# A change to a kernel

A Trainium2 kernel in raw Bass. Each change is traced through the code before it is run; then its result is given, and at the end why.

## The inputs

From the reference program:

~~~python
D_MODEL = 1024
BATCH = 1
SEQ = 1024
DEPTH = 2
GRID_W = 64
CTX_LEN = 256
N_EVEN = (DEPTH + 1) // 2
N_ODD = DEPTH // 2
EPS = 1e-6
ROPE_BASE = 10000.0
BLOCK = 128
F_GROUPS = 4
F_GROUP_DIM = 128
F_WIDTH = F_GROUPS * F_GROUP_DIM
MLA_HEADS = 8
MLA_NOPE = 64
MLA_ROPE = 32
MLA_V = 64
MLA_Q_RANK = 384
MLA_KV_RANK = 256
MLA_WIDTH = MLA_HEADS * MLA_V
MLA_SCALE = 1.0 / math.sqrt(MLA_NOPE + MLA_ROPE)
EVEN_SPLITS = (F_WIDTH, F_WIDTH, MLA_Q_RANK, MLA_KV_RANK, MLA_ROPE, MLA_WIDTH)
EVEN_IN = sum(EVEN_SPLITS)
KV_COL0 = 2 * F_WIDTH + MLA_Q_RANK
KV_COL1 = KV_COL0 + MLA_KV_RANK + MLA_ROPE
EVEN_OUT = F_WIDTH + MLA_WIDTH
GQA_HEADS = 16
GQA_KV_HEADS = 4
GQA_GROUP = GQA_HEADS // GQA_KV_HEADS
GQA_HEAD_DIM = 64
WINDOW = 128
GQA_Q = GQA_HEADS * GQA_HEAD_DIM
GQA_KV = GQA_KV_HEADS * GQA_HEAD_DIM
GQA_WIDTH = GQA_Q
GQA_SCALE = 1.0 / math.sqrt(GQA_HEAD_DIM)
ODD_SPLITS = (GQA_Q, GQA_KV, GQA_KV, GQA_WIDTH)
ODD_IN = sum(ODD_SPLITS)
N_EVEN_2 = (DEPTH + 1) // 2
def setup_inputs(seed=0):
    out = dict(first_inputs(seed))
    for name, value in second_inputs(seed + 1).items():
        if name != "x":
            out[name + "_2"] = value
    return out
def setup_inputs(seed=0):
    import zlib
    import numpy as np
    out = dict(_drawn_inputs(seed))
    spreads = {}
    factors = {'norm_g': 7.305,
     'e_q_norm': 8.0,
     'e_kv_norm': 8.0,
     'o_sink': 8.0,
     'lru_b_a_2': 64.0,
     'lru_b_x_2': 49.539}
    for name, (base, spread) in spreads.items():
        noise = np.random.default_rng([zlib.crc32(name.encode()), seed]).standard_normal(out[name].shape)
        drawn = base * np.exp(spread * noise) if base else spread * noise
        out[name] = __import__('jax').numpy.asarray(drawn.astype(out[name].dtype))
    for name, factor in factors.items():
        out[name] = (out[name] * factor).astype(out[name].dtype)
    return out
~~~

## The kernel

This version passes the check below. Parts that the changes do not touch are left out, as marked.

~~~python
from contextlib import ExitStack
import math
import numpy as np
import concourse.bass as bass
from concourse import mybir
F32 = mybir.dt.float32
F32R = mybir.dt.float32r
BF16 = mybir.dt.bfloat16
U32 = mybir.dt.uint32
ALU = mybir.AluOpType
ACT = mybir.ActivationFunctionType
AX_X = mybir.AxisListType.X
P = 128
D = 1024
KT = D // P
S = 1024
CTX = 256
NL, NCT = S // P, CTX // P
NT = NL + NCT
# ... lines 20 to 47 left out
CB_ID, CB_CAUSAL, CB_QD, CB_KD, CB_GC = 0, 128, 256, 260, 264
NCB = 266
CS_WIN, CS_STRICT, NCS = 0, 256, 384
TAB = 1024
# ... lines 52 to 103 left out
        self.own, self.ins, self.sem = own, ins, None
    def then_inc(self, sem, n):
        self.ins.then_inc(sem, n)
        self.own.count[sem.name] = self.own.count.get(sem.name, 0) + n
        self.sem, self.at = sem, self.own.count[sem.name]
        return self
# ... lines 110 to 121 left out
def build(nc, A, out):
    with ExitStack() as ctx:
        def sb(name, shape, dt=F32):
            return ctx.enter_context(nc.sbuf_tensor(name, shape, dt))
        def sem(name):
            return ctx.enter_context(nc.semaphore(name))
        PS = ctx.enter_context(nc.psum_tensor("PS", [P, 8 * 512], F32))
        with ExitStack() as twins:
            HT_R, MIXT_R, W_R, WORK_R = [
# ... lines 131 to 133 left out
        HT = sb("HT", [P, KT * COLS])
        MIXT = sb("MIXT", [P, KT, COLS])
        W = sb("W", [P, WS, WSLOT])
        WORK = sb("WORK", [P, 18176])
        BASE = sb("BASE", [P, NCB])
        TABL = sb("TABL", [P, TAB])
        VC = sb("VC", [P, 256])
        MOD = sb("MOD", [P, 2, 24, 2])
        ASC = sb("ASC", [P, 2, KT, 2])
        SM = sb("SM", [P, 96])
        SMX = sb("SMX", [P, 48])
        ONES = sb("ONES", [P, P])
# ... lines 146 to 148 left out
        IDENT = BASE[:, CB_ID:CB_ID + P]
# ... lines 150 to 153 left out
        HTv = HT[:, :].rearrange("p (k c) -> p k c", k=KT)
        def work(off, n):
            return WORK[:, off:off + n]
        XIN = [work(0, 1024), work(1024, 1024)]
        YB = [work(2048, 1024), work(3072, 1024)]
# ... lines 159 to 165 stand in the diff
        MROW = [work(16384, 512), work(16896, 512)]
        SC = work(17408, 256).rearrange("p (k c) -> p k c", k=KT)
# ... lines 168 to 170 left out
        HTR = HT_R[:, :].rearrange("p (k c) -> p k c", k=KT)
# ... lines 172 to 176 left out
        tab_in = sem("tab_in")
        bcast_in = sem("bcast_in")
        w_in = [sem(f"w_in{i}") for i in range(WS)]
        w_used = sem("w_used")
        first_x_in = [sem(f"first_x_in{i}") for i in range(NT)]
# ... lines 182 to 188 stand in the diff
        xn_done = sem("xn_done")
        unit_ready = sem("unit_ready")
        ev = {"act": sem("act_evicted"), "dve": sem("dve_evicted")}
        act_step = sem("act_step")
# ... lines 193 to 204 left out
        lower_ready = sem("lower_ready")
        dve_to_pe = sem("dve_to_pe")
# ... lines 207 to 212 stand in the diff
        stream_out = sem("stream_out")
        w_high = sem("w_high")
# ... lines 215 to 226 left out
        units, by_index, n_by = {}, [], {"act": 0, "dve": 0}
# ... lines 228 to 237 left out
        def open_unit(pe, key, by):
            assert key not in units, key
            bank = ring["next"]
            ring["next"] = (bank + 1) % ring["size"]
            n_by[by] += 1
            bank_is_free(pe, bank)
            units[key] = (len(by_index), by, n_by[by], PS[:, bank * 512:(bank + 1) * 512])
            by_index.append(key)
            last_in_bank[bank] = (by, n_by[by])
            return units[key][3]
        def view(eng, key):
            u, _, _, place = units[key]
            eng.wait_ge(unit_ready, u + 1)
            return place
        def take(eng, key, by):
            assert units[key][1] == by, (key, by)
            return view(eng, key)
        def pe_read(eng, key):
            eng.wait_ge(unit_ready, units[key][0] + 1)
        def landed(eng, *keys):
            for key in keys:
                _, b, n, _ = units[key]
                eng.wait_ge(ev[b], n)
        def rows_by_tile(w, c0, c1):
            return w.rearrange("(k p) n -> p k n", p=P)[:, :, c0:c1]
        mod_w = [A["w_mod"][l] for l in range(2)]
        e_in, e_out = A["e_w_in"][0], A["e_w_out"][0]
        o_in, o_out = A["o_w_in"][0], A["o_w_out"][0]
# ... lines 266 to 274 stand in the diff
                add(f"{name}{n}", rows_by_tile(e_in, c0 + 256 * n, c0 + 256 * n + 256))
        add("fft", A["t_fft"].rearrange("p (k n) -> p k n", k=1))
# ... lines 277 to 285 left out
        for name, c0, n in [("g_kv", 1024, 2), ("g_gate", 1536, 4), ("g_q", 0, 4)]:
# ... lines 287 to 291 left out
        for name, c0 in (("r_gate", 1024), ("s_gate", 3072)):
            for m in range(2):
                add(f"{name}{m}", rows_by_tile(r_in, c0 + 256 * m, c0 + 256 * m + 256))
        for name, c0 in (("r_qk", 0), ("r_v", 512), ("s_q", 1536), ("s_k", 2048), ("s_v", 2560)):
# ... lines 296 to 299 left out
        for name, c0 in (("l_x", 2048), ("l_gate", 2560), ("h_gate", 1536), ("h_f", 512), ("h_i", 1024), ("h_q", 0)):
# ... lines 301 to 368 left out
        E_HIGH = WORK_R[:, 5120:15360].rearrange("p (k c) -> p k c", k=KT)
# ... lines 370 to 403 left out
        split_at = {(b, i): n for n, (b, i) in enumerate(k for k in bounds if k[0])}
        h_early = {1: list(range(NCT)), 2: list(range(NCT, NCT + 4)), 3: list(range(NCT, NCT + 4))}
        h_before, cuts = {}, 0
        for b, i in bounds:
            if b in h_early:
                h_before[b, i] = cuts
# ... lines 410 to 416 stand in the diff
        LATE_MOD = MIXT[:, 4:8, :].rearrange("p k c -> p (k c)")[:, 0:WSLOT].rearrange("p (k n) -> p k n", k=KT)
# ... lines 418 to 442 left out
        mla.P = [work(3840, 1280), work(5120, 1280)]
        mla.RX = work(16896, 512)
        mla.PT = [work(6400, 1280), work(15616, 1280)]
        gqa.P = [HTv[:, 2 * n:2 * n + 2, 512:1152] for n in range(2)]
# ... lines 447 to 481 left out
        VG = work(5120, 2560).rearrange("p (t n) -> p t n", t=NT)
# ... lines 483 to 547 left out
        def _(pe):
            mm = nc.tensor.matmul
# ... lines 550 to 554 left out
            def end_chunk(name):
                assert chunk_at[name] == used[0], name
                used[0] += 1
                pe.sem_inc(w_used, 1)
            def finish_unit(ins):
                ins.then_inc(unit_ready, 1)
# ... lines 561 to 580 left out
            def h_split(b, i):
                if b == 0:
                    return pe.wait_ge(first_low, 6)
# ... lines 584 to 594 left out
            def split_n(b, key, i, name, by):
                bank = open_unit(pe, key, by)
                width = high_of(name).shape[2]
                h_split(b, i)
                for k in range(KT):
                    slab_split(name, k)
                    c = i * P
                    last = three_passes(bank[:, 0:width], (h_tile_part(b, i, k), HTR[:, k, c:c + P]),
                                        (high_of(name)[:, k, :], low_of(name)[:, k, :]), k)
                finish_unit(last)
            def first_t(key, name, f, g, by):
                bank = open_unit(pe, key, by)
                c0, c1 = TG[g]
                for k in range(KT):
                    pe.wait_ge(first_low, 2 * g + k // 4 + 1)
# ... lines 610 to 630 left out
            def mod_columns(l, m):
                landed(pe, ("mod", l, m))
                bank = open_unit(pe, ("modt", l, m), "dve")
                for f in range(4):
                    last = mm(bank[:, 2 * f:2 * f + 2], MROW[m % 2][:, f * P:(f + 1) * P], ROW_SUM, start=True, stop=True)
                finish_unit(last)
            def late_mod(name, u):
                if (name, u) in late_mod_after:
                    n = late_mod_after[name, u]
                    pe.wait_ge(mod_in, 16 * (n + 1))
# ... lines 641 to 652 stand in the diff
                x = XN[n % 2]
                for half in range(2):
                    transposes(("xt", b, i, half), [x[:, (4 * half + q) * P:(4 * half + q + 1) * P] for q in range(4)],
# ... lines 656 to 665 stand in the diff
                        bank = open_unit(pe, ("y", b, i, half), "dve" if b < 3 else "act")
                        c = slice(i * P, (i + 1) * P)
                        for k in range(KT):
                            if n == 0:
                                slab_split(f"{name}{half}", k)
                            high, low = HTR[:, k, c], MIXT_R[:, k, c]
                            wh, wl = high_of(f"{name}{half}")[:, k, :], low_of(f"{name}{half}")[:, k, :]
                            mm(bank, high, wh, start=k == 0, stop=False)
                            mm(bank, low, wh, start=False, stop=False)
                            last = mm(bank, high, wl, start=False, stop=k == KT - 1)
                        if i == tiles[-1]:
                            done_with(last, f"{name}{half}")
                            pe.wait_ge(w_used, used[0])
                            pe.sem_inc(unit_ready, 1)
                        else:
                            finish_unit(last)
                    if n == 0 and behind:
                        behind()
                    if n >= 2 and b < 4:
                        x_transposes(b, tiles[n - 2])
                if b < 4:
                    x_transposes(b, tiles[-2])
                    first()
                    x_transposes(b, tiles[-1])
# ... lines 690 to 732 left out
            for i in range(NT):
                x_transposes(0, i)
                if i in mod_after:
                    name = f"mod0_{mod_after[i]}"
                    mod_rows(0, mod_after[i], weights(pe, name))
                    pe.wait_ge(unit_ready, len(by_index))
# ... lines 739 to 745 stand in the diff
                        for r in range(2):
# ... lines 747 to 749 left out
                    pe.wait_ge(unit_ready, len(by_index))
# ... lines 751 to 780 left out
            pe.wait_ge(unit_ready, len(by_index))
# ... lines 782 to 789 left out
            pe.wait_ge(unit_ready, len(by_index))
# ... lines 791 to 803 left out
            pe.wait_ge(unit_ready, len(by_index))
# ... lines 805 to 818 left out
            pe.wait_ge(unit_ready, len(by_index))
# ... lines 820 to 822 left out
            def mla_q(t):
                for half in range(2):
                    project_n(("qn", t, half), t, wqb, 384 * half, 384 * half + 384, "dve", k_rows=3, src=QAT)
                if t == NT - 1:
                    pe.wait_ge(unit_ready, len(by_index))
# ... lines 828 to 854 left out
                landed(pe, ("rt", "mla", t, 0))
# ... lines 856 to 873 stand in the diff
                    for r in range(2):
                        split_t(1, ("g_gate", 2 * n + r, c0), f"g_gate{n}", r, g, "act")
                pe.wait_ge(unit_ready, len(by_index))
                end_chunk(f"g_gate{n}")
# ... lines 878 to 881 left out
            for n in range(4):
# ... lines 883 to 887 left out
                pe.wait_ge(unit_ready, len(by_index))
# ... lines 889 to 933 left out
            def gqa_values(p):
# ... lines 935 to 938 left out
                tiles = list(range(NCT)) + [NCT + kt for kt in range(lo, hi)]
# ... lines 940 to 955 left out
            for p in range(len(pairs) + 2):
# ... lines 957 to 961 left out
                    gqa_scale(p // 8 - 1)
# ... lines 963 to 969 stand in the diff
            set_ring(pe, BANKS)
# ... lines 971 to 975 left out
            for n in range(4):
# ... lines 977 to 979 left out
                pe.wait_ge(unit_ready, len(by_index))
# ... lines 981 to 1020 left out
            pe.wait_ge(unit_ready, len(by_index))
            end_chunk("r_qk")
            end_chunk("r_v")
            for name in ("s_q", "s_k"):
# ... lines 1025 to 1027 left out
                pe.wait_ge(unit_ready, len(by_index))
# ... lines 1029 to 1031 left out
            pe.wait_ge(unit_ready, len(by_index))
# ... lines 1033 to 1108 left out
            for n, name in enumerate(("l_x", "l_gate", "h_gate", "h_f", "h_i", "h_q")):
                for half_n in range(2):
                    if name == "h_i":
                        h_tiles(half_n)
                        pe.wait_ge(unit_ready, len(by_index))
# ... lines 1114 to 1126 left out
                    pe.wait_ge(unit_ready, len(by_index))
# ... lines 1128 to 1182 left out
        def _(act):
# ... lines 1184 to 1186 left out
            def link(ins):
                ins.then_inc(act_step, 1)
            def from_dve():
                got[0] += 1
                act.wait_ge(to_act, got[0])
            def give(ins):
                ins.then_inc(to_dve, 1)
# ... lines 1194 to 1213 left out
            f(SC[:, :, 1], VC[:, VA["c_ctx"]:VA["c_ctx"] + KT], ACT.Silu).then_inc(silu_ready, 1)
# ... lines 1215 to 1222 left out
            def x_evict(b, i):
                c = slice(i * P, (i + 1) * P)
                bank = take(act, ("xt", b, i, 0), "act")
                if b == 0:
                    f(HTv[:, 0:4, c], heads4(bank), ACT.Copy).then_inc(ev["act"], 1)
                    return
                for q in range(4):
                    if b < 2:
                        j = 0 if i >= NCT else 1
                        ins = f(HTv[:, q, c], bank[:, q * P:(q + 1) * P], ACT.Identity,
                                scale=ASC[:, b, q, j:j + 1], bias=MOD[:, b, q, j:j + 1])
                    else:
                        p = VB["pre"] + 8 * (b - 2) + q
                        ins = f(HTv[:, q, c], bank[:, q * P:(q + 1) * P], ACT.Copy, scale=VC[:, p:p + 1])
                ins.then_inc(ev["act"], 1)
            def y_rows(b, i):
                n = bound_at[b, i]
                for half in range(2):
                    bank = take(act, ("y", b, i, half), "act")
                    f(JUNK_OF[b][:, 0:512], bank, ACT.Square, accum_out=SM[:, 4 + half:5 + half])
                    f(YB[n % 2][:, half * 512:(half + 1) * 512], bank, ACT.Copy).then_inc(ev["act"], 1)
                from_dve()
                give(f(SM[:, 7:8], SM[:, 6:7], ACT.Sqrt, scale=1.0 / D, bias=EPSC[:, :]))
            def split_high(name, slab=None):
                high, was = split[name]
                if was is not None:
                    act.wait_ge(w_used, chunk_at[was] + 1)
                w = weights(act, name)
                m = slab_step[name]
                for k in range(0, KT, m):
                    if slab is None or slab == k:
                        f(high[:, k:k + m, :], w[:, k:k + m, :], ACT.Copy).then_inc(w_high, 1)
            def h_split_high(b, i):
                landed(act, ("xt", b, i, 0), ("xt", b, i, 1))
                for ks, high in h_cuts(b, i):
                    f(high, HTv[:, ks, i * P:(i + 1) * P], ACT.Copy).then_inc(h_high, 1)
            def high_parts(i):
                c = slice(i * P, (i + 1) * P)
                f(HTR[:, :, c], MIXT[:, :, c], ACT.Copy).then_inc(mix_high, 1)
            def boundary(b, first=None):
                tiles = [i for bb, i in bounds if bb == b]
                if b:
                    act.wait_ge(layer_done, closes[b])
                if b in (1, 3, 4):
                    high_parts(tiles[0])
# ... lines 1268 to 1273 stand in the diff
                            landed(act, ("rt", "gqa", tiles[n + 2] - NCT, 0), ("rt", "gqa", tiles[n + 2] - NCT, 1))
                        high_parts(tiles[n + 2])
# ... lines 1276 to 1281 left out
                    if n >= 2 and b < 4:
                        x_evict(b, tiles[n - 2])
                    if n >= 3 and b in h_early and tiles[n - 3] in h_early[b]:
                        h_split_high(b, tiles[n - 3])
                    if n == 6 and b in first_half:
                        split_high(first_half[b])
# ... lines 1288 to 1294 stand in the diff
                        first()
                    x_evict(b, tiles[-1])
                    if b == 3:
                        pe_read(act, ("xt", b, tiles[-1], 1))
                        for i in late[:-1]:
# ... lines 1300 to 1307 left out
            def copy_unit(key, dst, n, rows=P):
                bank = take(act, key, "act")
                f(dst, bank[0:rows, 0:n] if len(dst.shape) == 2 else bank[0:rows, 0:n].rearrange("p (h c) -> p h c", h=dst.shape[1]),
                  ACT.Copy).then_inc(ev["act"], 1)
# ... lines 1312 to 1328 left out
            def softmax(att, scale):
                def run(j):
                    from_dve()
                    t, h = att.jobs[j]
                    n = n_keys(att, t)
                    f(att.P[j % 2][:, 0:n], score_at(att, j)[:, 0:n], ACT.Exp, bias=NEG_MAX[:, h:h + 1], scale=scale,
# ... lines 1335 to 1351 stand in the diff
                    if g == 1 and u + 1 < len(e_halves):
                        split_high(e_halves[u + 1])
# ... lines 1354 to 1361 left out
            for n, (tag, ka) in enumerate([("l", k) for k in range(NL)] + [("c", k) for k in range(NCT)]):
# ... lines 1363 to 1365 left out
                for gp in range(2):
                    bank = take(act, ("fp", tag, ka, gp), "act")
                    f(FP[n % 2][:, 2 * gp:2 * gp + 2, :, :], bank.rearrange("p (g r c) -> p g r c", g=2, r=2), ACT.Copy).then_inc(ev["act"], 1)
# ... lines 1369 to 1382 left out
            for n in range(NT + 1):
                if n < NT:
                    row_rms(("kva", n), M_KVR, n, 1)
                if n:
# ... lines 1387 to 1390 left out
                    f(KPT[64:96, c], bank[64:96, 256:384], ACT.Copy).then_inc(ev["act"], 1)
            for h in range(1, MH, 2):
                for c0, c1 in TG:
                    copy_unit(("kt", h, c0), KT1[0:64, h, c0:c1], c1 - c0, rows=64)
            for t in range(1, NT, 2):
                copy_unit(("vm", t), VM[:, t, :], 512)
            def mla_qt(t):
                for half in range(2):
# ... lines 1399 to 1415 stand in the diff
                        bank = take(act, ("g_gate", 2 * n + r, c0), "act")
                        f(MIXT[:, 2 * n + r, c0:c1], bank, ACT.Silu).then_inc(ev["act"], 1)
                    if g == 0:
                        split_high(("g_gate2", "g_gate3", "g_q0", "g_q1")[n])
# ... lines 1420 to 1488 left out
            for name, dst, scale in (("s_q", SQT, S_SCALE), ("s_k", SKT, 1.0)):
                split_high("s_k" if name == "s_q" else "s_v")
                for c0, c1 in TGL:
                    for q in (1, 3):
                        bank = take(act, (name, q, c0), "act")
                        f(dst[:, q, c0 - CTX:c1 - CTX], bank, ACT.Copy, scale=scale).then_inc(ev["act"], 1)
# ... lines 1495 to 1563 left out
            def by_tiles(name, dst, q, g, c0):
                bank = take(act, (name, q, c0), "act")
                f(dst[:, 4 * g:4 * g + 4, q, :], bank.rearrange("p (t c) -> p t c", t=4), ACT.Copy).then_inc(ev["act"], 1)
# ... lines 1567 to 1620 left out
        def _(dve):
            class v:
                order = InOrder(dve, dve_step)
# ... lines 1624 to 1633 left out
            def link(ins):
                ins.then_inc(dve_step, 1)
# ... lines 1636 to 1638 left out
            def give(ins):
                ins.then_inc(to_act, 1)
# ... lines 1641 to 1647 left out
            v.tensor_copy(ID_BF, IDENT)
            v.tensor_copy(WIN_BF, STAGE[:, CS_WIN:CS_WIN + 2 * P])
            link(v.tensor_copy(STRICT_BF, STAGE[:, CS_STRICT:CS_STRICT + P]))
            bank = take(dve, "vc", "dve")
            v.tensor_copy(VC[:, 0:NVA], bank[:, 0:NVA])
# ... lines 1653 to 1662 stand in the diff
                bank = take(dve, ("modt", l, m), "dve")
                b0 = VA["b_mod"] + 24 * l + 4 * m
                v.tensor_tensor(MOD[:, l, 4 * m:4 * m + 4, :], bank[:, 0:8].rearrange("p (m j) -> p m j", j=2),
                                VC[:, b0:b0 + 4].unsqueeze(2).to_broadcast([P, 4, 2]), ALU.add).then_inc(ev["dve"], 1)
            def scales(l):
                landed(dve, ("modt", l, 3))
                g0 = VA["norm_g"] + 8 * l
                return v.scalar_tensor_tensor(ASC[:, l, :, :], MOD[:, l, 8:16, :], 1.0,
                                              VC[:, g0:g0 + 8].unsqueeze(2).to_broadcast([P, 8, 2]), ALU.add, ALU.mult)
            def late_mod(name, u):
                if (name, u) in late_mod_after:
# ... lines 1674 to 1687 stand in the diff
                for n in range(KT // m):
                    if slab is not None and slab != n:
                        continue
                    ks = slice(m * n, m * n + m)
                    dve.wait_ge(w_high, slabs_before[name] + n + 1)
                    v.tensor_tensor(low_of(name)[:, ks, :], w[:, ks, :], high_of(name)[:, ks, :], ALU.subtract).then_inc(w_low, 1)
            def h_split_low(b, i):
                c = slice(i * P, (i + 1) * P)
                for n, (ks, high) in enumerate(h_cuts(b, i)):
                    dve.wait_ge(h_high, h_before[b, i] + n + 1)
                    v.tensor_tensor(HTR[:, ks, c], HTv[:, ks, c], high, ALU.subtract).then_inc(h_low, 1)
# ... lines 1699 to 1708 left out
            def x_evict(b, i):
                c = slice(i * P, (i + 1) * P)
                bank = take(dve, ("xt", b, i, 1), "dve")
                if b == 0:
                    v.tensor_copy(HTv[:, 4:8, c], heads4(bank)).then_inc(ev["dve"], 1)
                    return
                for q in range(4):
                    if b < 2:
                        j = 0 if i >= NCT else 1
                        ins = v.tensor_scalar(HTv[:, 4 + q, c], bank[:, q * P:(q + 1) * P], ASC[:, b, 4 + q, j:j + 1],
                                              MOD[:, b, 4 + q, j:j + 1], ALU.mult, ALU.add)
                    else:
                        p = VB["pre"] + 8 * (b - 2) + 4 + q
                        ins = v.tensor_scalar(HTv[:, 4 + q, c], bank[:, q * P:(q + 1) * P], VC[:, p:p + 1], None, ALU.mult)
                ins.then_inc(ev["dve"], 1)
            def low_parts(b, i):
                c = slice(i * P, (i + 1) * P)
                dve.wait_ge(mix_high, split_at[b, i] + 1)
# ... lines 1727 to 1737 stand in the diff
                if b in (1, 3, 4):
                    low_parts(b, tiles[0])
                    for half in range(2):
                        split_low(f"{out_chunks[b]}{half}")
                    low_parts(b, tiles[1])
                for k, i in enumerate(tiles):
                    if b and k + 2 < len(tiles):
                        low_parts(b, tiles[k + 2])
                    n = bound_at[b, i]
                    x = XIN[n % 2]
# ... lines 1748 to 1753 stand in the diff
                            v.tensor_tensor(YB[n % 2][:, c], bank, g[:, c], ALU.mult).then_inc(ev["dve"], 1)
                        if k == 0 and behind:
# ... lines 1756 to 1779 left out
                    if k >= 3 and b in h_early and tiles[k - 3] in h_early[b]:
                        h_split_low(b, tiles[k - 3])
                    if k == 6 and b in first_half:
                        split_low(first_half[b])
                if b < 4:
# ... lines 1785 to 1795 stand in the diff
                    if b:
                        h_split_low(b, tiles[-1])
            def copy_unit(key, dst, n, rows=P):
                bank = take(dve, key, "dve")
                v.tensor_copy(dst, bank[0:rows, 0:n]).then_inc(ev["dve"], 1)
# ... lines 1801 to 1808 left out
            def attention(att, stat, prep, mix0, col0):
                J = len(att.jobs)
                for j in range(att.steps):
# ... lines 1812 to 1815 left out
                    if 0 <= jj < J and jj % 2:
# ... lines 1817 to 1820 left out
                        if att in recip_at and h == att.heads - 1:
# ... lines 1822 to 1824 left out
                            v.tensor_copy(att.RX.rearrange("p (h c) -> p h c", h=n),
                                          RECIP[:, 0:n].unsqueeze(2).to_broadcast([P, n, 64])).then_inc(recip_ready, 1)
# ... lines 1827 to 1842 left out
            def row_max(att, scale):
                def run(j):
# ... lines 1845 to 1847 left out
                    dve.wait_ge(s_ready, att.base + j + 1)
                    link(v.tensor_reduce(SM[:, c:c + 1], score_at(att, j)[:, 0:n], AX_X, ALU.max))
# ... lines 1850 to 1855 stand in the diff
                    norm_rows(0, i)
# ... lines 1857 to 1884 stand in the diff
                    if g == 1:
                        split_low(e_halves[u + 1])
# ... lines 1887 to 1928 left out
            dve.wait_ge(tab_in, 16)
# ... lines 1930 to 1981 left out
            def gqa_k(t):
                if t >= 2:
                    pe_read(dve, ("gkt", t - 2))
                bank = take(dve, ("gk", t), "dve")
                kn = KN2[t % 2].rearrange("p (h r c) -> p h r c", h=GKV, r=2)
                src = heads4(bank[:, 0:256])
                if t < NCT:
                    link(v.tensor_copy(kn[:, :, 0, :], src))
                else:
# ... lines 1991 to 2006 stand in the diff
                n, t = divmod(u, NL)
                bank = take(dve, ("gq", t, n), "dve")
                if u >= 4:
                    m = (u - 4) // 2
                    pe_read(dve, ("gqt", m % (NL // 2), m // (NL // 2)))
# ... lines 2012 to 2014 left out
            def gqa_out(p):
# ... lines 2016 to 2019 left out
                if a == GH // 2 - 1:
# ... lines 2021 to 2027 left out
                    v.tensor_copy(gqa.RX.rearrange("p a (h c) -> p a h c", h=2),
                                  RECIP.rearrange("p (a h) -> p a h", h=2).unsqueeze(3).to_broadcast([P, GH // 2, 2, 64])).then_inc(recip_ready, 1)
# ... lines 2030 to 2046 left out
            for p in range(len(pairs) + 2):
# ... lines 2048 to 2053 left out
                if 1 <= p <= len(pairs):
                    w = gqa.PT[(p - 1) % 2]
                    copy_unit(("pt", "gqa", p - 1, 1), w[:, 1, 0:512], 512)
                    if pair_units(p - 1) == 3:
                        bank = take(dve, ("pt", "gqa", p - 1, 2), "dve")
                        v.tensor_copy(w[:, :, 512:640], bank[:, 0:256].rearrange("p (h c) -> p h c", h=2)).then_inc(ev["dve"], 1)
# ... lines 2060 to 2068 stand in the diff
            boundary(2, lambda: gqa_scale(NL - 1))
            for name in r_halves[1:] + ["r_qk", "r_v"]:
                split_low(name)
            dve.wait_ge(tab_in, 48)
# ... lines 2073 to 2082 left out
            for t in range(NL + 2):
# ... lines 2084 to 2091 left out
                if 1 <= t <= NL:
                    u = t - 1
                    bank = take(dve, ("rs", u), "dve")
                    v.tensor_tensor(heads4(RSC[u % 2]), heads4(bank),
                                    BASE[:, CB_CAUSAL:CB_CAUSAL + P].unsqueeze(1).to_broadcast([P, 4, P]), ALU.mult).then_inc(ev["dve"], 1)
# ... lines 2097 to 2254 left out
            dve.wait_ge(tab_in, 64)
# ... lines 2256 to 2312 left out
        def _(pool):
            dma = pool.dma_start
            dma(BASE[:, :], A["t_base"]).then_inc(const_in, 16)
            dma(STAGE, A["t_stage"]).then_inc(const_in, 16)
            dma(SINK[:, :], A["o_sink"].broadcast_to([P, GH])).then_inc(const_in, 16)
# ... lines 2318 to 2326 left out
            def load(n):
                b, i = bounds[n]
                if n >= 2:
                    pool.wait_ge(xn_done, n - 1)
                    if n - 2 in stored:
                        pool.wait_ge(x_out[n % 2], 16 * stored[n - 2])
                dma(XIN[n % 2], rows_of(b, i, old)).then_inc(x_in[n % 2], 16)
# ... lines 2334 to 2339 left out
            def store(n):
                b, i = bounds[n]
                pool.wait_ge(xn_done, n + 1)
                if n in stored:
                    dma(rows_of(b, i, new), XIN[n % 2]).then_inc(x_out[n % 2], 16)
            def log_decays():
                order = InOrder(pool, pool_step)
# ... lines 2347 to 2349 left out
                for n in range(NL * NS):
# ... lines 2351 to 2355 left out
                    if s < LEVELS:
# ... lines 2357 to 2362 left out
                        ins = sub(dd[:, :, hf:size], bb[:, :, hf:size], mid, ALU.subtract)
                    elif s == LEVELS:
                        ins = copy(heads4(d), b)
                    else:
                        ins = sub(heads4(d), b[:, :, P - 1:P].to_broadcast([P, HH, P]), b, ALU.subtract)
# ... lines 2368 to 2379 stand in the diff
                pool.wait_ge(layer_done, closes[b])
                if b in (1, 2):
                    dma(TABL[:, :], A["t_tabs"][b]).then_inc(tab_in, 16)
                if b >= 2:
                    dst, src = {2: (GB_OF[2][1], A["final_g"].rearrange("(a n) -> a n", a=1)),
# ... lines 2385 to 2392 stand in the diff
                    if n in stored:
                        pool.wait_ge(x_out[n % 2], 16 * stored[n])
                pool.sem_inc(stream_out, 1)
                if b == 3:
                    pool.wait_ge(layer_done, 4)
                    nc.gpsimd.memset(TABL[:, :], 0.0).then_inc(zeroed, 1)
                    pool.wait_ge(zeroed, 1)
                    for g, name in enumerate(("lru_w_a_2", "lru_w_x_2")):
                        for q in range(8):
                            r = 64 * (q % 2)
                            dma(GW[r:r + 64, 4 * g + q // 2, r:r + 64], A[name][0, q]).then_inc(gw_in, 16)
                    pe_read(pool, ("lg", LT - 1, 1, 1))
                    dma(TABL[:, :], A["t_tabs"][3]).then_inc(tab_in, 16)
# ... lines 2406 to 2434 left out
~~~

## The check

Each version is built for the chip and then run in the instruction-level simulator with its race detector on. The run must end, and the outputs must be finite and agree with the reference within bounds. A version can fail by a data race, a semaphore race, a deadlock, NaN or inf, wrong values, a read of memory that it has not written, or a refusal by the build. The simulator fills memory that was never written with NaN and refuses most reads of bytes that still belong to an earlier tile.

## Change 1, to the kernel above

~~~diff
--- before.py
+++ after.py
@@ -159,7 +159,8 @@
         XN = [work(4096, 1024), work(5120, 1024)]
         GB_OF = {b: [work(6144, 1024), work(7168, 1024)] for b in (1, 3, 4)}
         GB_OF[2] = [work(8704, 1024), work(6144, 1024)]
-        DIAG_OF = {1: work(8192, 512), 2: work(7680, 512)}
+        FIRST_DIAG = {(1, 0): work(6144, 512), (1, 1): work(6656, 512), (0, 0): work(8192, 512), (0, 1): work(5120, 512)}
+        SECOND_DIAG = work(7680, 512)
         JUNK_OF = {b: work(8704, 1024) for b in range(5)}
         JUNK_OF[2] = work(7680, 1024)
         STAGE = work(9984, NCS)
@@ -182,7 +183,8 @@
         mod_in = sem("mod_in")
         sc_zero = sem("sc_zero")
         upper_scaled = sem("upper_scaled")
-        first_high = sem("first_high")
+        lower_high = sem("lower_high")
+        upper_high = sem("upper_high")
         first_low = sem("first_low")
         x_in = [sem(f"x_in{i}") for i in range(2)]
         x_out = [sem(f"x_out{i}") for i in range(2)]
@@ -207,6 +209,7 @@
         layer_done = sem("layer_done")
         zeroed = sem("zeroed")
         diag_ready = sem("diag_ready")
+        first_diag = sem("first_diag")
         silu_ready = sem("silu_ready")
         gw_in = sem("gw_in")
         rt_zero = sem("rt_zero")
@@ -266,9 +269,10 @@
         r_in, r_out = A["even_w_in_2"][0], A["even_w_out_2"][0]
         h_in, h_out = A["odd_w_in_2"][0], A["odd_w_out_2"][0]
         chunks = []
+        first_mods = (2, 3, 0, 1)
         def add(name, src):
             chunks.append((name, src))
-        for m in range(4):
+        for m in first_mods:
             add(f"mod0_{m}", rows_by_tile(mod_w[0], 512 * m, 512 * m + 512))
         for name, c0 in (("f_gate", 512), ("f_in", 0), ("m_gate", 1696)):
             for n in range(2):
@@ -410,7 +414,7 @@
                 cuts += len(h_cuts(b, i))
         TG = [(0, 256), (256, 768), (768, 1280)]
         TGL = TG[1:]
-        mod_after = {3: 0, 5: 1, 7: 2, 9: 3}
+        mod_after = dict(zip((3, 5, 7, 9), first_mods))
         late_mods = [(0, 4), (0, 5)] + [(1, m) for m in range(6)]
         late_mod_after = {("f_gate", u): n for n, u in enumerate((3, 5, 8, 10))}
         late_mod_after.update({("f_in", u): 4 + n for n, u in enumerate((1, 3, 5, 8))})
@@ -641,12 +645,15 @@
                     mod_rows(*late_mods[n], LATE_MOD)
                 elif (name, u - 1) in late_mod_after:
                     mod_columns(*late_mods[late_mod_after[name, u - 1]])
-            def gate_row(l, j, n):
-                gate_row.n += 1
-                pe.wait_ge(diag_ready, gate_row.n)
-                bank = open_unit(pe, ("gb", l, j, n), "dve")
-                finish_unit(mm(bank, ONES[:, :], DIAG_OF[l + 1], start=True, stop=True))
-            gate_row.n = 0
+            def first_gate_rows():
+                for m, (j, n) in enumerate(FIRST_DIAG):
+                    pe.wait_ge(first_diag, 4 * (m + 1))
+                    bank = open_unit(pe, ("gb", 0, j, n), "act")
+                    finish_unit(mm(bank, ONES[:, :], FIRST_DIAG[j, n], start=True, stop=True))
+            def gate_row(n):
+                pe.wait_ge(diag_ready, n + 1)
+                bank = open_unit(pe, ("gb", 1, 0, n), "dve")
+                finish_unit(mm(bank, ONES[:, :], SECOND_DIAG, start=True, stop=True))
             def x_transposes(b, i):
                 n = bound_at[b, i]
                 pe.wait_ge(xn_done, n + 1)
@@ -656,10 +663,6 @@
                                "act" if half == 0 else "dve")
             def boundary(b, name, first=None, behind=None):
                 tiles = [i for bb, i in bounds if bb == b]
-                if b == 1:
-                    for j in range(2):
-                        for n in range(2):
-                            gate_row(0, j, n)
                 for n, i in enumerate(tiles):
                     pe.wait_ge(mix_low, split_at[b, i] + 1)
                     for half in range(2):
@@ -739,7 +742,7 @@
                     end_chunk(name)
                 if i - 1 in mod_after:
                     mod_columns(0, mod_after[i - 1])
-            mod_columns(0, 3)
+            mod_columns(0, first_mods[-1])
             for name in ("f_gate", "f_in", "m_gate"):
                 for n in range(2):
                     for g, (c0, c1) in enumerate(TG):
@@ -856,18 +859,15 @@
             pe.sem_inc(layer_done, 1)
             def gqa_k(n):
                 split_n(1, ("gk", n), n, "g_kv0", "dve")
-            boundary(1, "e_out", lambda: [gqa_k(n) for n in range(NCT)])
+            boundary(1, "e_out", lambda: [gqa_k(n) for n in range(NCT)], first_gate_rows)
             for n in range(NCT, NT + 2):
                 if n < NT:
                     gqa_k(n)
+                split_n(1, ("gv", n - 2), n - 2, "g_kv1", "act")
                 landed(pe, ("gk", n - 2))
                 transposes(("gkt", n - 2), [KN2[n % 2][:, k * P:(k + 1) * P] for k in range(GKV)], "act")
-                if n == NT - 1:
-                    pe.wait_ge(unit_ready, len(by_index))
-                    end_chunk("g_kv0")
-            for n in range(NT):
-                split_n(1, ("gv", n), n, "g_kv1", "act")
             pe.wait_ge(unit_ready, len(by_index))
+            end_chunk("g_kv0")
             end_chunk("g_kv1")
             for n in range(4):
                 for g, (c0, _) in enumerate(TGL):
@@ -963,7 +963,7 @@
                 if 1 <= p <= len(pairs):
                     gqa_transposes(p - 1)
                 if p in (50, 52):
-                    gate_row(1, 0, (p - 50) // 2)
+                    gate_row((p - 50) // 2)
             pe.wait_ge(unit_ready, len(by_index))
             end_chunk("g_held")
             pe.sem_inc(layer_done, 1)
@@ -1268,6 +1268,9 @@
                     for half in range(2):
                         split_high(f"{out_chunks[b]}{half}")
                     high_parts(tiles[1])
+                if b == 1:
+                    for j, n in FIRST_DIAG:
+                        copy_unit(("gb", 0, j, n), GB_OF[1][j][:, n * 512:(n + 1) * 512], 512)
                 for n, i in enumerate(tiles):
                     if b and n + 2 < len(tiles):
                         if b == 2:
@@ -1288,7 +1291,12 @@
                 if b < 4:
                     x_evict(b, tiles[-2])
                     late = [i for i in tiles if b and i not in h_early[b]]
-                    if b in (1, 2):
+                    if b == 1:
+                        for i in late[:2]:
+                            h_split_high(b, i)
+                        x_evict(b, tiles[-1])
+                        return late[2:]
+                    if b == 2:
                         for i in late[:-1]:
                             h_split_high(b, i)
                     if first:
@@ -1335,17 +1343,25 @@
                       accum_out=SUMS[t % 2][:, h:h + 1]).then_inc(p_ready, 1)
                 return run
             boundary(0)
-            from_dve()
-            for g, (c0, c1) in enumerate(TG):
+            def lower_half(g):
+                c0, c1 = TG[g]
                 for q in range(4):
                     f(HTv[:, q, c0:c1], HTv[:, q, c0:c1], ACT.Identity,
                       scale=ASC[:, 0, q, g == 0:(g == 0) + 1], bias=MOD[:, 0, q, g == 0:(g == 0) + 1])
-                for ks in (slice(0, 4), slice(4, KT)):
-                    if ks.start:
-                        act.wait_ge(upper_scaled, g + 1)
-                    f(E_HIGH[:, ks, c0:c1], HTv[:, ks, c0:c1], ACT.Copy).then_inc(first_high, 1)
-                    if g == 0:
-                        split_high("f_gate0", ks.start)
+                f(E_HIGH[:, 0:4, c0:c1], HTv[:, 0:4, c0:c1], ACT.Copy).then_inc(lower_high, 1)
+            def upper_half(g):
+                c0, c1 = TG[g]
+                act.wait_ge(upper_scaled, g + 1)
+                f(E_HIGH[:, 4:KT, c0:c1], HTv[:, 4:KT, c0:c1], ACT.Copy).then_inc(upper_high, 1)
+            pe_read(act, ("xt", 0, NT - 1, 1))
+            from_dve()
+            lower_half(0)
+            lower_half(1)
+            upper_half(0)
+            split_high("f_gate0")
+            lower_half(2)
+            upper_half(1)
+            upper_half(2)
             for u, name in enumerate(e_halves):
                 what, n = divmod(u, 2)
                 for g, (c0, c1) in enumerate(TG):
@@ -1399,17 +1415,19 @@
                     copy_unit(("qt", t, half), QT1[t % 2][0:M_QK, 4 * half:4 * half + 4, :], 512, rows=M_QK)
             mla_qt(0)
             attention(mla, softmax(mla, M_SCALE), lambda t, h: mla_qt(t + 1) if t + 1 < NT and h == 4 else None)
-            boundary(1)
+            late = boundary(1)
             split_high("g_kv1")
+            h_split_high(1, late[0])
+            h_split_high(1, late[1])
             act.wait_ge(stream_out, 2)
             for n in range(NT):
+                copy_unit(("gv", n), VG[:, n, :], 256)
                 copy_unit(("gkt", n), KT2[:, :, n * P:(n + 1) * P], 512)
-                if n == 4:
+                if 2 + n < len(late):
+                    h_split_high(1, late[2 + n])
+                if n == 7:
                     split_high("g_gate0")
-            for n in range(NT):
-                copy_unit(("gv", n), VG[:, n, :], 256)
-                if n == 5:
-                    split_high("g_gate1")
+            split_high("g_gate1")
             for n in range(4):
                 for g, (c0, c1) in enumerate(TGL):
                     for r in range(2):
@@ -1653,10 +1671,9 @@
             v.tensor_copy(VC[:, 128:128 + NVB], bank[:, 128:128 + NVB]).then_inc(ev["dve"], 1)
             dve.wait_ge(ev["dve"], 1)
             def mod_rows(l, m):
-                if (l, m) in late_mods[2:]:
-                    pe_read(dve, ("modt",) + late_mods[late_mods.index((l, m)) - 2])
-                elif m >= 2:
-                    pe_read(dve, ("modt", 0, m - 2))
+                order = late_mods if (l, m) in late_mods else [(0, n) for n in first_mods]
+                if (l, m) in order[2:]:
+                    pe_read(dve, ("modt",) + order[order.index((l, m)) - 2])
                 bank = take(dve, ("mod", l, m), "dve")
                 v.tensor_copy(MROW[m % 2], bank).then_inc(ev["dve"], 1)
             def mod_columns(l, m):
@@ -1674,14 +1691,14 @@
                     mod_rows(*late_mods[late_mod_after[name, u]])
                 elif (name, u - 1) in late_mod_after:
                     mod_columns(*late_mods[late_mod_after[name, u - 1]])
-            def gate_diagonal(l, j, n):
+            def gate_diagonal(n):
                 for q in range(4):
                     m = 16 + 4 * n + q
-                    ins = v.tensor_scalar(DIAG_OF[l + 1][:, q * P:(q + 1) * P], IDENT, MOD[:, l, m, j:j + 1], None, ALU.mult)
+                    ins = v.tensor_scalar(SECOND_DIAG[:, q * P:(q + 1) * P], IDENT, MOD[:, 1, m, 0:1], None, ALU.mult)
                 ins.then_inc(diag_ready, 1)
-            def gate_row(l, j, n):
-                bank = take(dve, ("gb", l, j, n), "dve")
-                v.tensor_copy(GB_OF[l + 1][j][:, n * 512:(n + 1) * 512], bank).then_inc(ev["dve"], 1)
+            def gate_row(n):
+                bank = take(dve, ("gb", 1, 0, n), "dve")
+                v.tensor_copy(GB_OF[2][0][:, n * 512:(n + 1) * 512], bank).then_inc(ev["dve"], 1)
             def split_low(name, slab=None):
                 w = weights(dve, name)
                 m = slab_step[name]
@@ -1727,11 +1744,6 @@
                 v.tensor_tensor(MIXT_R[:, :, c], MIXT[:, :, c], HTR[:, :, c], ALU.subtract).then_inc(mix_low, 1)
             def boundary(b, behind=None, first=None):
                 tiles = [i for bb, i in bounds if bb == b]
-                if b == 1:
-                    for j in range(2):
-                        for n in range(2):
-                            gate_diagonal(0, j, n)
-                            gate_row(0, j, n)
                 if b >= 2:
                     dve.wait_ge(bcast_in, 16 * (b - 1))
                 GB = GB_OF.get(b)
@@ -1748,6 +1760,8 @@
                     dve.wait_ge(x_in[n % 2], 16 * x_loads(n))
                     if b in (1, 2):
                         g = GB[0 if i >= NCT else 1]
+                        if b == 1 and k == 0:
+                            landed(dve, ("gb", 0, 0, 1))
                         for half in range(2):
                             c = slice(half * 512, (half + 1) * 512)
                             bank = take(dve, ("y", b, i, half), "dve")
@@ -1785,11 +1799,13 @@
                     x_evict(b, tiles[-2])
                     late = [i for i in tiles if b and i not in h_early[b]]
                     if b in (1, 2):
-                        for i in late[:-1]:
+                        for i in late[:2] if b == 1 else late[:-1]:
                             h_split_low(b, i)
                     if first:
                         first()
                     x_evict(b, tiles[-1])
+                    if b == 1:
+                        return late[2:]
                     if b == 3:
                         for i in late[:-1]:
                             h_split_low(b, i)
@@ -1850,6 +1866,17 @@
                     neg = NEG_MAX[:, h:h + 1]
                     give(v.tensor_scalar(neg, SM[:, c:c + 1], -scale, None, ALU.mult))
                 return run
+            def scale_upper(g):
+                c0, c1 = TG[g]
+                for q in range(4, KT):
+                    ins = v.tensor_scalar(HTv[:, q, c0:c1], HTv[:, q, c0:c1], ASC[:, 0, q, g == 0:(g == 0) + 1],
+                                          MOD[:, 0, q, g == 0:(g == 0) + 1], ALU.mult, ALU.add)
+                ins.then_inc(upper_scaled, 1)
+            def low_half(g, n):
+                c0, c1 = TG[g]
+                ks = slice(4 * n, 4 * n + 4)
+                dve.wait_ge((lower_high, upper_high)[n], g + 1)
+                v.tensor_tensor(HTR[:, ks, c0:c1], HTv[:, ks, c0:c1], E_HIGH[:, ks, c0:c1], ALU.subtract).then_inc(first_low, 1)
             for i in range(NT + 2):
                 if i < NT:
                     dve.wait_ge(first_x_in[i], 16)
@@ -1857,28 +1884,29 @@
                 if i < 2:
                     continue
                 x_evict(0, i - 2)
+                if i - 2 == max(mod_after):
+                    low_half(0, 0)
                 if i - 2 in mod_after:
                     mod_rows(0, mod_after[i - 2])
                 if i - 3 in mod_after:
                     mod_columns(0, mod_after[i - 3])
-            mod_columns(0, 3)
-            give(scales(0))
-            def scale_upper(g):
-                c0, c1 = TG[g]
-                for q in range(4, KT):
-                    ins = v.tensor_scalar(HTv[:, q, c0:c1], HTv[:, q, c0:c1], ASC[:, 0, q, g == 0:(g == 0) + 1],
-                                          MOD[:, 0, q, g == 0:(g == 0) + 1], ALU.mult, ALU.add)
-                ins.then_inc(upper_scaled, 1)
+                if i - 3 == 5:
+                    link(scales(0))
+                if i - 3 == 7:
+                    landed(dve, ("modt", 0, mod_after[7]))
+                    give(v.memset(SM[:, 92:93], 0.0))
+            mod_columns(0, first_mods[-1])
+            landed(dve, ("modt", 0, first_mods[-1]))
             scale_upper(0)
             scale_upper(1)
-            for g, (c0, c1) in enumerate(TG):
-                for n, ks in enumerate((slice(0, 4), slice(4, KT))):
-                    dve.wait_ge(first_high, 2 * g + n + 1)
-                    v.tensor_tensor(HTR[:, ks, c0:c1], HTv[:, ks, c0:c1], E_HIGH[:, ks, c0:c1], ALU.subtract).then_inc(first_low, 1)
-                    if g == 0:
-                        split_low("f_gate0", n)
-                if g == 0:
-                    scale_upper(2)
+            low_half(0, 1)
+            for n in range(2):
+                split_low("f_gate0", n)
+            low_half(1, 0)
+            scale_upper(2)
+            low_half(1, 1)
+            low_half(2, 0)
+            low_half(2, 1)
             for u, name in enumerate(e_halves[:4]):
                 what, n = divmod(u, 2)
                 for g, (c0, c1) in enumerate(TG):
@@ -1991,16 +2019,18 @@
                     link(rope(kn[:, :, 0, :], src, C2[:, t - NCT], S2[:, t - NCT], heads4(TMP2), GKV, GD))
                 v.tensor_copy(kn[:, :, 1, :], kn[:, :, 0, :]).then_inc(ev["dve"], 1)
             dve.wait_ge(layer_done, 1)
-            boundary(1, first=lambda: [gqa_k(t) for t in range(NCT)])
+            late = boundary(1, first=lambda: [gqa_k(t) for t in range(NCT)])
             C2 = TABL[:, 0:512].rearrange("p (t c) -> p t c", t=NL)
             S2 = TABL[:, 512:1024].rearrange("p (t c) -> p t c", t=NL)
             dve.wait_ge(tab_in, 32)
             split_low("g_kv1")
+            h_split_low(1, late[0])
+            h_split_low(1, late[1])
             for t in range(NCT, NT):
                 gqa_k(t)
-                if t == 4:
-                    split_low("g_gate0")
-            for name in ("g_gate1", "g_gate2", "g_gate3", "g_q0", "g_q1"):
+                if t < len(late):
+                    h_split_low(1, late[t])
+            for name in ("g_gate0", "g_gate1", "g_gate2", "g_gate3", "g_q0", "g_q1"):
                 split_low(name)
             v.tensor_scalar(NEG_SINK, SINK[:, :], -1.0, None, ALU.mult)
             for u in range(4 * NL):
@@ -2060,9 +2090,9 @@
                 if 17 <= p < 49 and p % 2 == 1:
                     split_low(f"o_out{(p - 17) // 16}", (p - 17) // 2 % KT)
                 if p in (50, 52):
-                    gate_row(1, 0, (p - 50) // 2)
+                    gate_row((p - 50) // 2)
                 if p in (48, 50):
-                    gate_diagonal(1, 0, (p - 48) // 2)
+                    gate_diagonal((p - 48) // 2)
                 if p in (55, 57):
                     low_parts(2, NCT + (p - 55) // 2)
             dve.wait_ge(layer_done, 2)
@@ -2368,12 +2398,12 @@
                     ins.then_inc(diff_ready, 1)
             for i in range(NT):
                 dma(FIRST_X[i], rows_of(0, i, old)).then_inc(first_x_in[i], 16)
-            dma(TABL[:, :], A["t_tabs"][0]).then_inc(tab_in, 16)
             pe_read(pool, ("f_gate", 0, 0))
             for n, (l, m) in enumerate(late_mods):
                 if n:
                     pe_read(pool, ("mod",) + late_mods[n - 1])
                 dma(LATE_MOD, rows_by_tile(mod_w[l], 512 * m, 512 * m + 512)).then_inc(mod_in, 16)
+            dma(TABL[:, :], A["t_tabs"][0]).then_inc(tab_in, 16)
             pool.sem_inc(stream_out, 1)
             for b in range(1, 5):
                 ns = [n for n, (bb, _) in enumerate(bounds) if bb == b]
@@ -2385,8 +2415,15 @@
                                 3: (GB_OF[3][1], A["post_norm_w_2"][0:1, :]), 4: (GB_OF[4][0], A["post_norm_w_2"][1:2, :])}[b]
                     dma(dst, src.broadcast_to([P, D])).then_inc(bcast_in, 16)
                 load(ns[0])
+                if b == 1:
+                    load(ns[1])
+                    for j, n in FIRST_DIAG:
+                        for q in range(4):
+                            m = 16 + 4 * n + q
+                            nc.gpsimd.tensor_tensor(FIRST_DIAG[j, n][:, q * P:(q + 1) * P], IDENT, MOD[:, 0, m, j:j + 1].to_broadcast([P, P]),
+                                                    ALU.mult).then_inc(first_diag, 1)
                 for n in ns:
-                    if n + 1 in ns:
+                    if n + 1 in ns and not (b == 1 and n == ns[0]):
                         load(n + 1)
                     store(n)
                 for n in (ns[-2], ns[-1]):
~~~

### Trace

1. Hunks in order.
   - `FIRST_DIAG` takes four WORK places (6144, 6656, 8192, 5120) and `SECOND_DIAG` takes 7680.
   - `first_high` splits into `lower_high` and `upper_high`; `first_diag` is new.
   - `first_mods = (2, 3, 0, 1)` reorders chunks and `mod_after`.
   - PE: `first_gate_rows` runs behind tile 0 of boundary 1, and gv units interleave with gk and gkt.
   - ACT: evicts the gb units, reorders the first split, returns `late` from boundary 1, and interleaves gv.
   - DVE: `mod_rows` ordering, early `scales(0)`, `low_half`, late splits inside the gqa loop.
   - Pool: the TABL load moves after the late mods; diagonals are built with `gpsimd.tensor_tensor`.

2. Modulation order. Mods 2 and 3 fill MOD 8..15, mods 0 and 1 fill MOD 0..7. `scales(0)` runs at i=8, after `mod_columns(0, 3)`, and `landed(dve, ("modt", l, 3))` covers mod 2 as the earlier count. At i=10 `mod_columns(0, 0)` fills MOD 0..3, exactly the biases of `lower_half`. MOD 4..7 come from mod 1 after the loop, before `scale_upper(0)`. Values agree.

3. MROW reuse. The order 2,3,0,1 has parities 0,1,0,1. (0,0) waits for modt (0,2) and (0,1) for modt (0,3). Does (0,4), which no longer has a `pe_read`, overwrite MROW[0] too soon? Its last reader is modt (0,0), and DVE has already done `take(dve, ("modt", 0, 0))`, which waits `unit_ready`. (0,5) is covered by modt (0,1) likewise. Closed.

4. Does ACT see ASC? The handoff is now on a memset of SM column 92. Between `link(scales(0))` at i=8 and that memset stand `norm_rows(0, 9)` and `landed(dve, ("modt", 0, 0))`, a wait on an increment of a later DVE instruction. The Trainium skill calls the VectorE queue strict FIFO, so that later increment follows the scales write. The count of gives from DVE to ACT is unchanged here: one. The body of `class v` is left out.

5. E_HIGH occupies 5120..15360 and overlaps XN[1] at 5120..6144. ACT now starts before DVE finishes its loop. Tile 9 is transposed from XN[1]; `pe_read(act, ("xt", 0, NT - 1, 1))` waits for the last transpose of it. That unit also follows `xn_done` 10, so all norm rows are finished. MROW (16384 up) and SC (17408 up) are outside.

6. Waits of the first split.
   - ACT: lower 0, lower 1, upper 0 (upper_scaled 1), f_gate0, lower 2, upper 1 (2), upper 2 (3).
   - DVE: low(0,0) needs lower_high 1; scale 0, scale 1; low(0,1) needs upper_high 1; the two f_gate0 slabs; low(1,0) needs lower_high 2; scale 2; low(1,1), low(2,0), low(2,1).
   - Could low(0,0) at i=11 hang? ACT needs the give of i=10 and xt tile 9, which PE issues before `mod_rows(0, 1)`. Neither needs DVE beyond i=10. No cycle.
   - `first_low` rises in the order (0,0),(0,1),(1,0),(1,1),(2,0),(2,1), matching `2 * g + k // 4 + 1`.

7. TABL load. It now follows the late mods, whose PE units lie in f_gate and f_in. The printed consumer is `dve.wait_ge(tab_in, 16)`, after the e-halves code. The count is unchanged and no late mod waits on it.

8. Pool diagonals. Operands are IDENT in SBUF and a [P,1] MOD column broadcast to [P,P], fp32 into SBUF; GpSimd touches no PSUM. MOD 16..23 are written by late mods (0,4),(0,5); `layer_done` comes after PE has waited on later DVE evictions such as `landed(pe, ("rt", "mla", t, 0))`. `load(ns[1])` is n=11 and waits `xn_done` 10, already reached from boundary 0, so Pool does not stall.

9. Diagonal overlaps. GB_OF[1] is 6144..7168 and 7168..8192.
   - Units run (1,0),(1,1),(0,0),(0,1). The first two evict to 7168..8192, free of diagonals.
   - (0,0) evicts over the diagonal at 6144, but taking that unit waits for a `unit_ready` later than the matmul that read it. (0,1) over 6656 likewise.
   - The diagonal at 5120 lies in XN[1]. Tile 0 of boundary 1 is n=10 and uses XN[0]; n=11 uses XN[1] only after DVE takes y of tile 1, which PE issues after `behind()`. Ordered.
   - The diagonal at 8192..8704 ends where JUNK 8704 begins.
   - Old mla.P[1] and PT share these bytes; their PE readers precede layer_done 1.

10. Eviction order and cycle at boundary 1. PE opens y0, y1 (dve), then four gb (act), then later xt. ACT evicts the four gb before any x_evict, so the `ev["act"]` numbers match. DVE at k=0 waits `landed(dve, ("gb", 0, 0, 1))`, the last of the four, before evicting y. This needs six banks at once. The ring size set before boundary 1 is in left-out lines; PSUM has eight banks, and `set_ring(pe, BANKS)` is the form printed before boundary 2. DVE's `low_parts(tiles[2])` waits for an ACT copy issued after the gb copies, which need Pool and PE, and of DVE only what it issued before. No cycle in the printed lines.

11. Late splits, taking the tiles in bounds order. Late is 2..9. Both engines split 2,3 in the boundary, return 4..9, then split 4,5. ACT adds 6,7,8,9 at n=0..3; DVE adds them after gqa_k(2..5). The order equals `h_before`. PE needs tile 6 at n=6; DVE's split of 6 needs ACT past gv(0), gkt(0), which PE issued at n=2. Tile 9 needs ACT n=3, issued by PE at n=5. ACT waits `stream_out` 2, which depends only on stores of finished rows.

12. gqa interleave. PE issues gv(n-2), then gkt(n-2); ACT copies gv(n), then gkt(n): same order. DVE `gqa_k(t)` waits gkt(t-2): for t=2 this needs landed gk(0), done in `first`. `split_high("g_gate0")` at n=7 might wait for the g_kv0 chunk, now ended after the loop. Only gv8, gkt8, gv9, gkt9 remain then, four ACT banks, and DVE's gk evictions do not depend on that split. `g_gate1` follows the whole loop. `end_chunk` keeps chunk order.

13. VG (5120..7680) is now written while DVE still runs gqa_k. GB_OF[1] and XN[1] are finished by then: the gv unit follows all transposes, and `stream_out` 2 follows the last `xn_done`. The places of KN2 and TMP2 are left out, so an overlap there cannot be shown.

14. Nothing printed yields a fault. The riskiest new access is the Pool diagonal in XN[1], closed by DVE's take of the tile 1 y unit behind `first_gate_rows`; next is the early E_HIGH write, closed by `pe_read(act, ("xt", 0, NT - 1, 1))`. The remaining doubt is the hidden ring size and the hidden places of KN2 and TMP2. The forecast is a pass.

Verdict before the run: it passes the check (chance of passing: 77 in 100).

### Result

The version passed the check. It also gave the right result on a Trainium2 chip.

## Why change 1 passed

A near version failed with a data race:

~~~text
RaceCondition: Single-core race (core 0)
WRITE(WORK_R) without proper synchronization with prior op READ(WORK) which is PE instruction #115, but this WRITE is only synchronized with PE instructions through #114.
Prior Instruction I-210 :  PE Matmult wait:S[dve_evicted]>=12 out=[dt.float32@PS_set+1024:[[4096, 128], [1, 128]]] in=[dt.float32@BASE_set:[[266, 128], [1, 128]], dt.float32@WORK_set+5632:[[18176, 128], [1, 128]]] start_tensor_calc=True stop_tensor_calc=True is_transpose=True tile_size=(128, 128) tile_position=(0, 0) 
[cut]
~~~

From that version to this one:

~~~diff
--- before.py
+++ after.py
@@ -1354,4 +1354,5 @@
                 act.wait_ge(upper_scaled, g + 1)
                 f(E_HIGH[:, 4:KT, c0:c1], HTv[:, 4:KT, c0:c1], ACT.Copy).then_inc(upper_high, 1)
+            pe_read(act, ("xt", 0, NT - 1, 1))
             from_dve()
             lower_half(0)
~~~

The easiest place to break is the early start of ACT's first split. `E_HIGH` covers WORK 5120 to 15360 and so lies over `XN[1]`, 5120 to 6144. Before the change, ACT started on `give(scales(0))`, issued after DVE had taken every xt unit, tile 9's half 1 included. Now the handoff is the memset at i=10, when DVE has evicted only through tile 8. ACT's own `x_evict` takes just half 0 of tile 9. Nothing then orders ACT's `E_HIGH` writes after half 1's transposes.

The near version lacks only `pe_read(act, ("xt", 0, NT - 1, 1))`. Its message names a PE transpose reading WORK at 5632, which is 5120 + 4 * 128, the first block of half 1, with ordering only through #114. The wait `dve_evicted>=12` fits tile 9: with eight banks in the ring, the unit eight before it is modt (0, 3), the twelfth DVE eviction. The writing instruction is cut; it is likely the `E_HIGH` copy in `lower_half(1)`, whose first row covers WORK 5376 to 5888; that of `lower_half(0)` covers only 5120 to 5376 of `XN[1]` and misses the block at 5632.

The deciding rule, from the message and the code, is that a write over shared bytes must wait for the last PE read; `unit_ready` of half 1 gives that. The full kernel passed in the simulator and, separately, gave the right result on the chip.

The trace in hindsight. Step 5 decided it: it found `E_HIGH` over `XN[1]` and named the added wait. Step 10 rested on the unseen ring size for its six banks; the pass settles that no hang occurs, and the near message's `dve_evicted>=12` fits a ring of eight in the first phase. Step 13 left the places of `KN2` and `TMP2` open; the simulator pass shows no race there. Step 4 leaned on FIFO order with the body of `class v` left out. The Trainium skill's VectorE page warns that its drain does not make a same-engine read-after-write safe, but step 4's read is ACT's, behind a wait on a later DVE increment; the chip run gave right values.

To carry over. When a handoff between engines is moved earlier, list every read that the old, later handoff covered by position, and check that each buffer overlapping the new early writes has its last PE reader waited for, both halves of a tile included.
